# A change to a kernel

A Trainium2 kernel in raw Bass. Each change is traced through the code before it is run; then its result is given, and at the end why.

## The inputs

From the reference program:

~~~python
D_MODEL = 1024
BATCH = 1
SEQ = 256
DEPTH = 2
CHUNK = 64
N_MIXERS = 2
CONV_WIDTH = 31
HGRN_EXPAND = 128
HGRN_HEADS = D_MODEL // HGRN_EXPAND
HEAD_K = HGRN_EXPAND
HEAD_V = D_MODEL // HGRN_HEADS
FFN_DIM = 2816
N_EXPERTS = 8
TOP_K = 2
EXPERT_DIM = 3584
N_EVEN = (DEPTH + 1) // 2
N_ODD = DEPTH // 2
EPS = 1e-6
kernel_name = "hybrid_conformer_hgrn2_moe_trunk"
_drawn_inputs = setup_inputs
def setup_inputs(seed: int = 0) -> dict:
    key = jax.random.key(seed)
    ks = jax.random.split(key, 24)
    d, f32 = D_MODEL, jnp.float32
    def nrm(k, shape, fan_in, scale=1.0):
        return jax.random.normal(k, shape, f32) * (scale * fan_in ** -0.5)
    def gain(k, shape):
        return 1.0 + 0.05 * jax.random.normal(k, shape, f32)
    def bias(k, shape):
        return 0.02 * jax.random.normal(k, shape, f32)
    return {
        "x": jax.random.normal(ks[0], (BATCH, SEQ, d), f32),
        "norm_g": gain(ks[1], (DEPTH, 4, d)),
        "conv_w_in": nrm(ks[2], (N_EVEN, d, 2 * d), d),
        "conv_b_in": bias(ks[3], (N_EVEN, 2 * d)),
        "conv_dw_w": nrm(ks[4], (N_EVEN, CONV_WIDTH, d), CONV_WIDTH),
        "conv_dw_b": bias(ks[5], (N_EVEN, d)),
        "conv_ln_g": gain(ks[6], (N_EVEN, d)),
        "conv_ln_b": bias(ks[7], (N_EVEN, d)),
        "conv_w_out": nrm(ks[8], (N_EVEN, d, d), d),
        "conv_b_out": bias(ks[9], (N_EVEN, d)),
        "hgrn_w_in": nrm(ks[10], (N_ODD, d, 4 * d), d),
        "hgrn_lower_bounds": 0.5 * jax.random.normal(ks[11], (DEPTH, d), f32),
        "hgrn_norm_g": gain(ks[12], (N_ODD, HEAD_V)),
        "hgrn_w_out": nrm(ks[13], (N_ODD, d, d), d),
        "ffn_w_gu": nrm(ks[14], (N_EVEN, d, 2 * FFN_DIM), d),
        "ffn_w_down": nrm(ks[15], (N_EVEN, FFN_DIM, d), FFN_DIM),
        "moe_router": nrm(ks[16], (N_ODD, d, N_EXPERTS), d),
        "moe_w_gu": nrm(ks[17], (N_ODD, N_EXPERTS, d, 2 * EXPERT_DIM), d),
        "moe_w_down": nrm(ks[18], (N_ODD, N_EXPERTS, EXPERT_DIM, d), EXPERT_DIM),
    }
def setup_inputs(seed=0):
    import zlib
    import numpy as np
    out = dict(_drawn_inputs(seed))
    spreads = {}
    factors = {}
    for name, (base, spread) in spreads.items():
        noise = np.random.default_rng([zlib.crc32(name.encode()), seed]).standard_normal(out[name].shape)
        drawn = base * np.exp(spread * noise) if base else spread * noise
        out[name] = __import__('jax').numpy.asarray(drawn.astype(out[name].dtype))
    for name, factor in factors.items():
        out[name] = (out[name] * factor).astype(out[name].dtype)
    return out
~~~

## The kernel

This version passes the check below. Parts that the changes do not touch are left out, as marked.

~~~python
from contextlib import ExitStack
import concourse.bass as bass
from concourse import mybir
F32 = mybir.dt.float32
F32R = mybir.dt.float32r
I32 = mybir.dt.int32
U32 = mybir.dt.uint32
ACT = mybir.ActivationFunctionType
ALU = mybir.AluOpType
AX = mybir.AxisListType
P = 128
EPS = 1e-6
BANK = 512
PIECE = 2048
SCATTER_BANKS = (3, 4, 7, 2)
RAW_RING = 6
SPLIT_RING = 3
def trunk(nc, x, norm_g, conv_w_in, conv_b_in, conv_dw_w, conv_dw_b, conv_ln_g, conv_ln_b,
          conv_w_out, conv_b_out, hgrn_w_in, hgrn_lower_bounds, hgrn_norm_g, hgrn_w_out,
          ffn_w_gu, ffn_w_down, moe_router, moe_w_gu, moe_w_down, out):
    _, S, D = x.shape
    TT = S // P
    KT = D // P
    W = conv_dw_w.shape[1]
    FFN = ffn_w_down.shape[1]
    E = moe_router.shape[2]
    ED = moe_w_down.shape[2]
    HEADS = D // P
    HB = HEADS * TT
    FFN_CHUNK = 256
    FFN_STEPS = FFN // FFN_CHUNK
    MOE_CHUNK = 512
    MOE_STEPS = ED // MOE_CHUNK
# ... lines 34 to 36 left out
    CONV_IN = 0
    CONV_OUT = CONV_IN + 2 * D * KT * P // (P * PIECE)
    FFN0 = CONV_OUT + D * D // (P * PIECE)
    HGRN_QF = FFN0 + 3 * FFN_STEPS
    HGRN_VG = HGRN_QF + 2 * D * D // (P * PIECE)
    HGRN_OUT = HGRN_VG + 2 * D * D // (P * PIECE)
    MOE = HGRN_OUT + D * D // (P * PIECE)
    EXPERT_PIECES = 6 * MOE_STEPS
    EXPERT_TURNS = EXPERT_PIECES // RAW_RING
    with ExitStack() as ctx:
        def sb(name, shape, dt=F32):
            return ctx.enter_context(nc.sbuf_tensor(name, shape, dt))
        def sem(name):
            return ctx.enter_context(nc.semaphore(name))
        raw = sb("raw", [P, RAW_RING, PIECE])
        w_hi = sb("w_hi", [P, SPLIT_RING, PIECE], F32R)
        w_lo = sb("w_lo", [P, SPLIT_RING, PIECE], F32R)
        xt_hi = sb("xt_hi", [P, KT, S], F32R)
        xt_lo = sb("xt_lo", [P, KT, S], F32R)
# ... lines 56 to 58 left out
        row = sb("row", [P, 2, D])
        scratch = sb("scratch", [P, 17408])
        cols = sb("cols", [P, 376])
        ident = sb("ident", [P, P])
        ones = sb("ones", [P, P])
        before = sb("before", [P, P])
# ... lines 65 to 67 left out
        ssq = sb("ssq", [P, TT])
        var = sb("var", [P, HB])
        root = sb("root", [P, HB])
        rstd = sb("rstd", [P, HB])
        newton = sb("newton", [P, 2, HB])
# ... lines 73 to 89 left out
        eps = sb("eps", [P, 1])
        tick = sb("tick", [P, 1])
# ... lines 92 to 100 left out
        tok = Cut.take(TT * D).rearrange("p (t d) -> p t d", t=TT)
        junk = Cut.take(TT * D)
        Cut.at = 3 * TT * D
        biased = Cut.take(TT * D).rearrange("p (t d) -> p t d", t=TT)
# ... lines 105 to 126 left out
        ho = hq.rearrange("p (t d) -> p t d", t=TT)
        hsq = hk
        Cut.at = 0
        mx = Cut.take(TT * D).rearrange("p (t d) -> p t d", t=TT)
        Cut.take(TT * D)
        Cut.take(1024)
        acc = Cut.take(TT * D).rearrange("p (t d) -> p t d", t=TT)
# ... lines 134 to 138 left out
        psum = ctx.enter_context(nc.psum_tensor("psum", [P, 8, BANK], F32))
        LBD = hgrn_lower_bounds.shape[0]
        NG = 0
        B_IN = NG + 8 * KT
        DW_B = B_IN + 2 * KT
        LN_G = DW_B + KT
        LN_B = LN_G + KT
# ... lines 146 to 151 left out
        def tap_col(w, k):
            a, b = divmod(w, HALF_W)
# ... lines 154 to 159 stand in the diff
        piece_used = sem("piece_used")
        x_loaded = sem("x_loaded")
        rows_loaded = sem("rows_loaded")
        small_loaded = sem("small_loaded")
        row_loaded = [sem(f"row_loaded{i}") for i in range(2)]
        row_used = [sem(f"row_used{i}") for i in range(2)]
        consts_ready = sem("consts_ready")
# ... lines 167 to 172 left out
        squares_ready = sem("squares_ready")
        gained = sem("gained")
        tile_done = sem("tile_done")
# ... lines 176 to 178 left out
        root_ready = sem("root_ready")
        normed = sem("normed")
        turned = sem("turned")
        turn_hi = sem("turn_hi")
        turn_lo = sem("turn_lo")
        source_ready = sem("source_ready")
        residual_ready = sem("residual_ready")
# ... lines 186 to 195 left out
        conv_lo = sem("conv_lo")
# ... lines 197 to 243 left out
        out_stored = sem("out_stored")
        block = ctx.enter_context(nc.Block())
        def bank(i, n=1):
            return psum[:, i:i + n, :].rearrange("p b c -> p (b c)")
        @block.sync
        def _(sp):
            def load(p, parts, turns=0):
                if p >= RAW_RING:
                    sp.wait_ge(lo_ready, turns * RAW_RING + (p - RAW_RING + 1))
                for dst, src in parts:
                    sp.dma_start(dst, src).then_inc(raw_loaded[p % RAW_RING], 32 // len(parts))
            def by_channel(p, w, k0, c0, c1=None):
                r = w.rearrange("(k p) n -> p k n", p=P)[:, k0:k0 + 4, :]
                d = raw[:, p % RAW_RING, :].rearrange("p (k n) -> p k n", k=4)
                if c1 is None:
                    return [(d, r[:, :, bass.ds(c0, 512)])]
                return [(d[:, :, 0:256], r[:, :, bass.ds(c0, 256)]), (d[:, :, 256:512], r[:, :, bass.ds(c1, 256)])]
# ... lines 261 to 267 stand in the diff
                (DW_B, LN_G, conv_dw_b.rearrange("l (k c) -> (l k) c", c=P)),
                (LN_G, LN_B, conv_ln_g.rearrange("l (k c) -> (l k) c", c=P)),
# ... lines 270 to 272 left out
            for a, b, src in first_group:
                sp.dma_start(prow[a:b, 0, :], src).then_inc(rows_loaded, 16)
# ... lines 275 to 323 left out
            sp.wait_ge(tables_ready, 1)
            jobs = sp.value_load(jobs_n[0:1, 0:1], min_val=E, max_val=JOBS)
# ... lines 326 to 334 stand in the diff
            nc.gpsimd.memset(ones[:], 1.0).then_inc(consts_ready, 1)
            nc.gpsimd.iota(slot_i[:], pattern=[[1, P]], base=0, channel_multiplier=0)
# ... lines 337 to 355 left out
        def _(pe):
            mm = nc.tensor.matmul
            def wait_hi(p, turns=0):
# ... lines 359 to 374 stand in the diff
                    wv = part[:, p % SPLIT_RING, :].rearrange("p (k n) -> p k n", k=4)
                    for kk in range(4):
                        for b in range(4):
                            for rhs in rhss:
                                first = kh == 0 and kk == 0 and b % 2 == 0 and part is w_hi and rhs is xt_hi
                                last = mm(psum[:, banks + b // 2, (b % 2) * S:(b % 2 + 1) * S],
                                          wv[:, kk, b * P:(b + 1) * P], rhs[:, 4 * kh + kk, :],
# ... lines 382 to 415 stand in the diff
            pe.wait_ge(rows_loaded, 8 * 16)
            n = (W - HALF_W) * KT
            nc.tensor.transpose(psum[:, 4, 0:ROWS0], prow[0:ROWS0, 0, :], ident[0:ROWS0, 0:ROWS0])
            nc.tensor.transpose(psum[:, 4, P:P + HALF_W * KT], prow[0:HALF_W * KT, 1, :],
                                ident[0:HALF_W * KT, 0:HALF_W * KT])
            nc.tensor.transpose(psum[:, 4, P + HALF_W * KT:P + HALF_W * KT + n], prow[0:n, 2, :],
                                ident[0:n, 0:n]).then_inc(cols_turned, 1)
# ... lines 423 to 429 left out
            def channel_sum(k):
                if k in PE_CONV:
                    pe.wait_ge(tensor_conv_done, PE_CONV.index(k) + 1)
# ... lines 433 to 445 stand in the diff
            conv_taps(1)
            for k in range(4):
                channel_sum(k)
            conv_taps(2)
            for k in range(4, KT):
                last = channel_sum(k)
            last.then_inc(mean_sum, 1)
            for k in range(KT):
# ... lines 454 to 463 stand in the diff
                    for t in range(TT):
                        last = nc.tensor.transpose(psum[:, 2, k * S + t * P:k * S + (t + 1) * P],
                                                   hid[:, t * 256 + k * P:t * 256 + (k + 1) * P], ident[:])
                last.then_inc(ffn_turned, 1)
            def ffn_hidden(k, t):
                return ht_hi[:, k * S + t * P:k * S + (t + 1) * P], ht_lo[:, k * S + t * P:k * S + (t + 1) * P]
# ... lines 470 to 483 stand in the diff
                for j in range(2):
# ... lines 485 to 493 stand in the diff
                for kh in range(2):
                    channel_out(HGRN_QF + 2 * c + kh, kh, 2 * (c % 2))
            def scores(n):
# ... lines 497 to 500 left out
                for b in range(HEADS if n == len(LEVELS) + 1 else HB):
# ... lines 502 to 513 left out
                    last = mm(out_b, keys, queries, start=True, stop=True)
                last.then_inc(level_scores, 1)
            pe.wait_ge(k_ready, 4)
            pe.wait_ge(q_ready, 4)
            for n in range(8):
# ... lines 519 to 525 stand in the diff
            scores(len(LEVELS) + 1)
            pe.wait_ge(level_taken, len(LEVELS) + 2)
            pe.wait_ge(vg_out, 4)
            for t in range(TT):
                for hd in range(HEADS):
                    o = psum[:, 4 + 2 * t + hd // 4, (hd % 4) * P:(hd % 4 + 1) * P]
                    b = (hd * TT + t) * P
                    if t:
                        mm(o, s_cross[:, hd * P:(hd + 1) * P], hv[:, hd * P:(hd + 1) * P], start=True, stop=False)
# ... lines 535 to 548 stand in the diff
                        last = mm(psum[:, 7, t * E:(t + 1) * E], a[:, k, t * P:(t + 1) * P], b[:, k, :],
                                  start=i == 0 and k == 0, stop=i == 2 and k == KT - 1)
            last.then_inc(logits_done, 1)
# ... lines 552 to 559 left out
            def moe_turn(n):
                pe.wait_ge(moe_hid, n + 2)
                for k in range(4):
                    last = nc.tensor.transpose(psum[:, 2, k * P:(k + 1) * P], hid[:, k * P:(k + 1) * P], ident[:])
                last.then_inc(moe_turned, 1)
            def slot_hidden(k0):
                return lambda k, t: (ht_hi[:, (k0 + k) * P:(k0 + k + 1) * P],
                                     ht_lo[:, (k0 + k) * P:(k0 + k + 1) * P])
# ... lines 568 to 580 stand in the diff
                    for t in range(TT):
                        last = mm(psum[:, 3 + k // 4, (k % 4) * P:(k % 4 + 1) * P], mx[:, t, k * P:(k + 1) * P],
                                  pick[:, t, :], start=t == 0, stop=t == TT - 1)
                    if k % 4 == 3:
                        last.then_inc(gathered, 1)
            def scatter(j):
                pe.wait_ge(y_ready, j + 1)
                pe.wait_ge(pick_t_ready, j + 1)
                for t in range(TT):
                    for half in range(2):
                        mm(psum[:, SCATTER_BANKS[2 * t + half], :], pick_t[:, t * P:(t + 1) * P],
                           ysb[:, half * BANK:(half + 1) * BANK], start=True, stop=True).then_inc(scattered, 1)
            gather(0)
            with pe.Fori(0, jobs) as j:
# ... lines 595 to 604 stand in the diff
                last.then_inc(pick_turned, 1)
                moe_step(j * MOE_STEPS, turns, True)
                with pe.Fori(1, MOE_STEPS - 1) as c:
                    moe_step(j * MOE_STEPS + c, turns + c)
                n = j * MOE_STEPS + (MOE_STEPS - 1)
                moe_turn(n)
# ... lines 611 to 617 stand in the diff
        def _(act):
            fn = nc.scalar.activation
            warmed = [0]
            def hi(p, turns=0):
                act.wait_ge(raw_loaded[p % RAW_RING], turns * 32 + 32 * (p // RAW_RING + 1))
                if p >= SPLIT_RING:
                    act.wait_ge(piece_used, turns * RAW_RING + (p - SPLIT_RING + 1))
                fn(w_hi[:, p % SPLIT_RING, :], raw[:, p % RAW_RING, :], ACT.Copy).then_inc(hi_ready, 1)
            def load_table(func):
                fn(warm[:, warmed[0]:warmed[0] + 1], ones[:, 0:1], func)
# ... lines 628 to 670 stand in the diff
                for w in taps:
# ... lines 672 to 674 left out
                    fn(diag[:, w, :], ident[:], ACT.Copy, scale=cols[:, col:col + 1]).then_inc(diag_ready, 1)
            def gate_sigmoid(c):
# ... lines 677 to 679 left out
                for b in range(2):
                    k = 2 * c + b
                    fn(conv_sig[:, 2 * (c % 2) + b, :], psum[:, 2 * (c % 2) + 1, b * S:(b + 1) * S], ACT.Sigmoid,
                       bias=cols[:, B_IN + KT + k:B_IN + KT + k + 1]).then_inc(glu_sig, 1)
            def take_conv(i):
                k = PE_CONV[i]
                act.wait_ge(diag_used, W * (i + 1))
                fn(conv_y[:, k, :], psum[:, 6 + i % 2, 0:S], ACT.Identity,
                   bias=cols[:, DW_B + k:DW_B + k + 1]).then_inc(tensor_conv_done, 1)
# ... lines 689 to 715 left out
            for k in range(KT):
                act.wait_ge(conv_scaled, k + 1)
                fn(conv_sq[:, k, :], conv_y[:, k, :], ACT.Silu, scale=cols[:, LN_G + k:LN_G + k + 1],
                   bias=cols[:, LN_B + k:LN_B + k + 1]).then_inc(conv_act, 1)
                if k % 2:
                    act.wait_ge(conv_act, k + 1)
                    fn(xt_hi[:, k - 1:k + 1, :], conv_sq[:, k - 1:k + 1, :], ACT.Copy).then_inc(conv_hi, 1)
# ... lines 723 to 732 stand in the diff
            def ffn_act(c, p):
                fn(act_sb.rearrange("p (t n) -> p t n", t=TT), psum[:, 0:TT, 0:FFN_CHUNK], ACT.Silu).then_inc(
                    ffn_silu, 1)
            def ffn_round(c):
                act.wait_ge(ffn_turned, c + 1)
                fn(ht_hi[:], bank(2), ACT.Copy).then_inc(ffn_ht_hi, 1)
# ... lines 739 to 752 left out
            hi(HGRN_QF)
# ... lines 754 to 762 stand in the diff
            for c in range(4):
                used(HGRN_QF + 2 * c + 1)
                fn(hk[:, c * 512:(c + 1) * 512], bank(2 * (c % 2) + 1), ACT.Sigmoid).then_inc(qf_sig, 1)
                fn(hq[:, c * 512:(c + 1) * 512], bank(2 * (c % 2)), ACT.Sigmoid).then_inc(qf_sig, 1)
# ... lines 767 to 791 left out
            fn(hog, hog, ACT.Silu).then_inc(og_ready, 1)
            for t in range(TT):
                act.wait_ge(o_proj, t + 1)
                fn(hsq[:, t * D:(t + 1) * D], bank(4 + 2 * t, 2), ACT.Square).then_inc(o_squared, 1)
            load_table(ACT.Sqrt)
            for t in range(TT):
# ... lines 798 to 811 stand in the diff
            jobs = act.value_load(jobs_n[0:1, 0:1], min_val=E, max_val=JOBS)
            def moe_act(n, p, turns):
                act.wait_ge(piece_used, turns * RAW_RING + (p + 1))
                act.wait_ge(moe_hid, n + 1)
                fn(act_sb, bank(0), ACT.Silu).then_inc(moe_silu, 1)
# ... lines 817 to 837 left out
            with act.Fori(0, jobs) as j:
# ... lines 839 to 852 left out
                for p in range(2):
                    hi(MOE + 4 + p, turns + (MOE_STEPS - 1))
                moe_round(n + (MOE_STEPS - 1))
# ... lines 856 to 862 stand in the diff
            steps = [0]
            def step(ins):
                steps[0] += 1
                ins.then_inc(dve_step, 1)
                dve.wait_ge(dve_step, steps[0])
            def lo(p, turns=0):
                dve.wait_ge(hi_ready, turns * RAW_RING + (p + 1))
                v.tensor_tensor(w_lo[:, p % SPLIT_RING, :], raw[:, p % RAW_RING, :],
                                w_hi[:, p % SPLIT_RING, :].bitcast(F32), ALU.subtract).then_inc(lo_ready, 1)
            def inverse_root(r, va, ro, nw):
                step(v.reciprocal(ro, ro))
# ... lines 874 to 925 stand in the diff
            UNROLL = 6
            def glu(c):
                for b in range(2):
                    k = 2 * c + b
                    dve.wait_ge(glu_sig, k + 1)
                    ins = v.scalar_tensor_tensor(
# ... lines 932 to 984 left out
            for k in range(KT):
                v.scalar_tensor_tensor(out=conv_y[:, k, :], in0=conv_y[:, k, :], scalar=-0.5, in1=conv_r,
                                       op0=ALU.mult, op1=ALU.mult).then_inc(conv_scaled, 1)
            for n in range(4):
                dve.wait_ge(conv_hi, n + 1)
                pair = slice(2 * n, 2 * n + 2)
                v.tensor_tensor(xt_lo[:, pair, :], conv_sq[:, pair, :], xt_hi[:, pair, :].bitcast(F32),
                                ALU.subtract).then_inc(conv_lo, 1)
            lo(CONV_OUT + 3)
# ... lines 994 to 1014 stand in the diff
            step(v.tensor_tensor(lb_c[:, 0, :], lb_t[:, 3, :], lb_t[:, 5, :], ALU.mult))
            step(v.tensor_scalar(lb_c[:, 1, :], lb_c[:, 0, :], -1.0, 1.0, ALU.mult, ALU.add))
# ... lines 1017 to 1042 left out
            lo(HGRN_QF - 1)
            ffn_mult(FFN_STEPS - 1)
# ... lines 1045 to 1053 stand in the diff
                part = slice(c * 512, (c + 1) * 512)
                dve.wait_ge(qf_sig, 2 * c + 1)
                for k in (2 * c, 2 * c + 1):
                    one = slice(k * S, (k + 1) * S)
                    ins = v.tensor_scalar(lev[0][:, one], hk[:, one], lb_c[:, 1, k:k + 1], lb_c[:, 0, k:k + 1],
# ... lines 1059 to 1133 left out
            for t in range(TT):
                one = slice(t * HEADS, (t + 1) * HEADS)
# ... lines 1136 to 1140 left out
            for t in range(TT):
                one = slice(t * HEADS, (t + 1) * HEADS)
# ... lines 1143 to 1145 left out
                inverse_root(rstd[:, one], var[:, one], root[:, one], newton[:, 0, one])
                scale = rstd[:, one].rearrange("p (b a) -> p b a", a=1).to_broadcast([P, HEADS, P])
# ... lines 1148 to 1163 stand in the diff
            v.tensor_tensor(router_lo[:], router[:], router_hi[:].bitcast(F32), ALU.subtract).then_inc(router_split, 1)
# ... lines 1165 to 1171 stand in the diff
                step(v.max(top[:, t, :], logits[:, t, :]))
                step(v.max_index(top_i[:, t, :], top[:, t, :], logits[:, t, :]))
            step(v.tensor_copy(top_f[:], top_i[:]))
            v.tensor_tensor(weight[:, 0, :], top[:, :, 1], top[:, :, 0], ALU.subtract).then_inc(gate_arg, 1)
# ... lines 1176 to 1242 left out
            with dve.Fori(0, jobs) as j:
# ... lines 1244 to 1256 left out
                moe_rest(n + (MOE_STEPS - 1))
                gather_rest(j + 1)
# ... lines 1259 to 1265 stand in the diff
def kernel(**inputs):
    import numpy as np
# ... lines 1268 to 1279 left out
~~~

## The check

Each version is built for the chip and then run in the instruction-level simulator with its race detector on. The run must end, and the outputs must be finite and agree with the reference within bounds. A version can fail by a data race, a semaphore race, a deadlock, NaN or inf, wrong values, a read of memory that it has not written, or a refusal by the build. The simulator fills memory that was never written with NaN and refuses most reads of bytes that still belong to an earlier tile. The race detector takes semaphore waits and drains, with what follows from them, as order. Queue order serves between TensorE's matmuls and transposes, except in the row-tile case below; on another engine it does not order a compute instruction's write after an earlier compute instruction's read, whatever the distance. It also counts as data races, when nothing orders them, two engines on one PSUM bank and 32-partition quadrant, reads included; two matmuls from different row tiles of one tiling mode into one bank and quadrant; and two Pool instructions in which different Q7 cores both read or both write the same 16 partitions, the cores being counted from each operand's start partition. A wait on an engine's compute instruction covers its earlier compute instructions. Most reads of SBUF or PSUM bytes last written under another tensor's name are refused, padding included.

## Change 1, to the kernel above

~~~diff
--- before.py
+++ after.py
@@ -154,6 +154,10 @@
             return TAPS + a * (HALF_W * KT) + b * KT + k
         def group_bank(n):
             return 4 + 2 * (n % 2)
+        def norm_no(n, t, pre):
+            if n < 0:
+                return t
+            return TT + 2 * TT * n + (t if n == 3 else 2 * t + pre)
         raw_loaded = [sem(f"raw_loaded{i}") for i in range(RAW_RING)]
         hi_ready = sem("hi_ready")
         lo_ready = sem("lo_ready")
@@ -261,7 +265,8 @@
             def by_row(p, w, r0):
                 d = raw[:, p % RAW_RING, :].rearrange("p (k n) -> p k n", k=2)
                 return [(d, w[bass.ds(r0, 2 * P), :].rearrange("(k p) n -> p k n", p=P))]
-            sp.dma_start(h[:], x[0].rearrange("(t p) d -> p t d", p=P)).then_inc(x_loaded, 16)
+            for t in range(TT):
+                sp.dma_start(h[:, t, :], x[0, t * P:(t + 1) * P, :]).then_inc(x_loaded, 16)
             first_group = [
                 (0, B_IN, norm_g.rearrange("l n (k c) -> (l n k) c", c=P)),
                 (B_IN, DW_B, conv_b_in.rearrange("l (k c) -> (l k) c", c=P)),
@@ -326,9 +331,10 @@
             with sp.If(jobs > E):
                 with sp.Fori(0, E) as e:
                     expert(e, (e + E) * EXPERT_TURNS)
-            sp.wait_ge(residual_ready, 4 * TT)
-            sp.dma_start(out[0].rearrange("(t p) d -> p t d", p=P), h[:]).then_inc(out_stored, 16)
-            sp.wait_ge(out_stored, 16)
+            for t in range(TT):
+                sp.wait_ge(residual_ready, 3 * TT + t + 1)
+                sp.dma_start(out[0, t * P:(t + 1) * P, :], h[:, t, :]).then_inc(out_stored, 16)
+            sp.wait_ge(out_stored, TT * 16)
         @block.gpsimd
         def _(pool):
             nc.gpsimd.memset(eps[:], EPS)
@@ -359,16 +365,15 @@
                 pe.wait_ge(hi_ready, turns * RAW_RING + (p + 1))
             def wait_lo(p, turns=0):
                 pe.wait_ge(lo_ready, turns * RAW_RING + (p + 1))
-            def turn(n, src):
-                for t in range(TT):
-                    pe.wait_ge(normed, TT * n + t + 1)
-                    for k in range(KT):
-                        last = nc.tensor.transpose(psum[:, k // 2, (k % 2) * S + t * P:(k % 2) * S + (t + 1) * P],
-                                                   src[:, t, k * P:(k + 1) * P], ident[:])
-                        if k % 2 and t:
-                            last.then_inc(turned, 1)
-            def half_turned(n, kh):
-                pe.wait_ge(turn_lo, 4 * n + 2 * kh + 2)
+            def turn(n, t, src):
+                pe.wait_ge(normed, TT * n + t + 1)
+                for k in range(KT):
+                    last = nc.tensor.transpose(psum[:, 2 * t + k // 4, (k % 4) * P:(k % 4 + 1) * P],
+                                               src[:, t, k * P:(k + 1) * P], ident[:])
+                    if k % 4 == 3:
+                        last.then_inc(turned, 1)
+            def tile_turned(n, t):
+                pe.wait_ge(turn_lo, 4 * n + 2 * t + 2)
             def channel_out(p, kh, banks):
                 for part, rhss in ((w_hi, (xt_hi, xt_lo)), (w_lo, (xt_hi,))):
                     (wait_hi if part is w_hi else wait_lo)(p)
@@ -382,34 +387,38 @@
                                           start=first, stop=kh == 1 and kk == 3 and part is w_lo,
                                           skip_group_check=True)
                 last.then_inc(piece_used, 1)
-            def token_cols(p, kh, banks, tiles, turns=0):
+            def token_cols(p, kh, banks, tiles, turns=0, signal=piece_used):
                 for part, lhss in ((w_hi, (xt_hi, xt_lo)), (w_lo, (xt_hi,))):
                     (wait_hi if part is w_hi else wait_lo)(p, turns)
                     wv = part[:, p % SPLIT_RING, :].rearrange("p (k n) -> p k n", k=4)
                     for kk in range(4):
-                        for t in range(tiles):
+                        for t in tiles:
                             for lhs in lhss:
                                 last = mm(psum[:, banks[t], :], lhs[:, 4 * kh + kk, t * P:(t + 1) * P], wv[:, kk, :],
                                           start=kh == 0 and kk == 0 and part is w_hi and lhs is xt_hi,
                                           stop=kh == 1 and kk == 3 and part is w_lo)
-                last.then_inc(piece_used, 1)
-            def token_rows(p, operands, banks, tiles, first, final, turns=0):
-                split = final and tiles == 2
-                for group in ((0,), (1,)) if split else (range(tiles),):
-                    for part in (w_hi, w_lo):
-                        (wait_hi if part is w_hi else wait_lo)(p, turns)
-                        wv = part[:, p % SPLIT_RING, :].rearrange("p (k n) -> p k n", k=2)
-                        for kk in range(2):
-                            for t in group:
-                                for i, lhs in enumerate(operands(kk, t)[:2 if part is w_hi else 1]):
-                                    for half in range(2):
-                                        last = mm(psum[:, banks + 2 * t + half, :], lhs,
-                                                  wv[:, kk, half * BANK:(half + 1) * BANK],
-                                                  start=first and kk == 0 and part is w_hi and i == 0,
-                                                  stop=final and kk == 1 and part is w_lo)
-                    if split and 0 in group:
-                        last.then_inc(tile_done, 1)
-                last.then_inc(piece_used, 1)
+                if signal is not None:
+                    last.then_inc(signal, 1)
+            def token_rows(p, operands, banks, tiles, first, final, turns=0, signal=piece_used):
+                for part in (w_hi, w_lo):
+                    (wait_hi if part is w_hi else wait_lo)(p, turns)
+                    wv = part[:, p % SPLIT_RING, :].rearrange("p (k n) -> p k n", k=2)
+                    for kk in range(2):
+                        for t in tiles:
+                            for i, lhs in enumerate(operands(kk, t)[:2 if part is w_hi else 1]):
+                                for half in range(2):
+                                    last = mm(psum[:, banks + 2 * t + half, :], lhs,
+                                              wv[:, kk, half * BANK:(half + 1) * BANK],
+                                              start=first and kk == 0 and part is w_hi and i == 0,
+                                              stop=final and kk == 1 and part is w_lo)
+                if signal is not None:
+                    last.then_inc(signal, 1)
+            both = tuple(range(TT))
+            def last_rows(p0, n0, count):
+                for t in both:
+                    for n in range(count):
+                        done = piece_used if t else (tile_done if n == count - 1 else None)
+                        token_rows(p0 + n0 + n, from_xt(2 * (n0 + n)), 4, (t,), False, n == count - 1, signal=done)
             def from_xt(k0):
                 return lambda k, t: (xt_hi[:, k0 + k, t * P:(t + 1) * P], xt_lo[:, k0 + k, t * P:(t + 1) * P])
             pe.wait_ge(consts_ready, 4)
@@ -433,13 +442,14 @@
                 else:
                     pe.wait_ge(conv_done, DVE_CONV.index(k) + 1)
                 return mm(psum[:, 4, 0:S], ones[:], conv_y[:, k, :], start=k == 0, stop=k == KT - 1)
-            turn(0, tok)
+            for t in both:
+                turn(0, t, tok)
             for c in range(4):
                 if c >= 2:
                     pe.wait_ge(glu_out, c - 1)
                 for kh in range(2):
                     if c == 0:
-                        half_turned(0, 1)
+                        tile_turned(0, 1)
                     channel_out(CONV_IN + 2 * c + kh, kh, 2 * (c % 2))
                 if c == 2:
                     conv_taps(0)
@@ -454,10 +464,11 @@
                 pe.wait_ge(conv_squared, k + 1)
                 last = mm(psum[:, 5, 0:S], ones[:], conv_sq[:, k, :], start=k == 0, stop=k == KT - 1)
             last.then_inc(var_sum, 1)
-            for n in range(4):
+            for n in range(2):
                 pe.wait_ge(conv_lo, n + 1)
-                token_rows(CONV_OUT + n, from_xt(2 * n), 4, TT, n == 0, n == 3)
-            turn(1, tok)
+                token_rows(CONV_OUT + n, from_xt(2 * n), 4, both, n == 0, False)
+            pe.wait_ge(conv_lo, 4)
+            last_rows(CONV_OUT, 2, 2)
             def ffn_turn(c):
                 pe.wait_ge(ffn_hid, c + 1)
                 for k in range(2):
@@ -470,14 +481,19 @@
             def ffn_step(j, c, i, opens=False):
                 p = FFN0 + 2 + 3 * j
                 pe.wait_ge(ffn_hid, c + 1)
-                token_cols(p, 0, (0, 1), TT, i)
+                token_cols(p, 0, (0, 1), both, i)
                 ffn_turn(c)
-                token_cols(p + 1, 1, (0, 1), TT, i)
+                token_cols(p + 1, 1, (0, 1), both, i)
                 pe.wait_ge(ffn_ht_lo, c + 1)
-                token_rows(p + 2, ffn_hidden, 4, TT, opens, False, i)
-            half_turned(1, 1)
+                token_rows(p + 2, ffn_hidden, 4, both, opens, False, i)
+            turn(1, 0, tok)
+            tile_turned(1, 0)
+            token_cols(FFN0, 0, (0, 1), (0,), signal=None)
+            turn(1, 1, tok)
+            token_cols(FFN0 + 1, 1, (0, 1), (0,), signal=None)
+            tile_turned(1, 1)
             for kh in range(2):
-                token_cols(FFN0 + kh, kh, (0, 1), TT)
+                token_cols(FFN0 + kh, kh, (0, 1), (1,))
             for j in range(2):
                 ffn_step(j, j, 0, j == 0)
             with pe.Fori(1, FFN_STEPS // 2) as i:
@@ -485,9 +501,11 @@
                     ffn_step(j, i * 2 + j, i)
             ffn_turn(FFN_STEPS - 1)
             pe.wait_ge(ffn_ht_lo, FFN_STEPS)
-            token_rows(HGRN_QF - 1, ffn_hidden, 4, TT, False, True)
-            turn(2, tok)
-            half_turned(2, 1)
+            for t in both:
+                token_rows(HGRN_QF - 1, ffn_hidden, 4, (t,), False, True, signal=piece_used if t else tile_done)
+            for t in both:
+                turn(2, t, tok)
+            tile_turned(2, 1)
             for c in range(4):
                 if c >= 2:
                     pe.wait_ge(q_ready, c - 1)
@@ -519,7 +537,7 @@
                 c, kh = divmod(n, 2)
                 if c >= 2:
                     pe.wait_ge(vg_out, c - 1)
-                token_cols(HGRN_VG + n, kh, (2 * (c % 2), 2 * (c % 2) + 1), TT)
+                token_cols(HGRN_VG + n, kh, (2 * (c % 2), 2 * (c % 2) + 1), both)
                 if n:
                     scores(n - 1)
             scores(len(LEVELS))
@@ -535,14 +553,20 @@
                     last = mm(o, s_same[:, b:b + P], hv[:, t * D + hd * P:t * D + (hd + 1) * P],
                               start=t == 0, stop=True)
                 last.then_inc(o_proj, 1)
-            turn(3, ho)
-            for n in range(4):
-                half_turned(3, n // 2)
-                token_rows(HGRN_OUT + n, from_xt(2 * n), 4, TT, n == 0, n == 3)
-            turn(4, mx)
-            half_turned(4, 1)
+            turn(3, 0, ho)
+            tile_turned(3, 0)
+            token_rows(HGRN_OUT, from_xt(0), 4, (0,), True, False, signal=None)
+            turn(3, 1, ho)
+            token_rows(HGRN_OUT + 1, from_xt(2), 4, (0,), False, False, signal=None)
+            tile_turned(3, 1)
+            for n in range(2):
+                token_rows(HGRN_OUT + n, from_xt(2 * n), 4, (1,), n == 0, False)
+            last_rows(HGRN_OUT, 2, 2)
+            for t in both:
+                turn(4, t, mx)
             pe.wait_ge(router_split, 1)
-            for t in range(TT):
+            for t in both:
+                tile_turned(4, t)
                 ops = ((xt_hi, router_hi), (xt_lo, router_hi), (xt_hi, router_lo))
                 for i, (a, b) in enumerate(ops):
                     for k in range(KT):
@@ -568,13 +592,13 @@
             def moe_step(n, turns, opens=False):
                 pe.wait_ge(moe_silu, n + 1)
                 for kh in range(2):
-                    token_cols(MOE + 4 + kh, kh, (0,), 1, turns)
+                    token_cols(MOE + 4 + kh, kh, (0,), (0,), turns)
                 moe_turn(n)
                 for kh in range(2):
-                    token_cols(MOE + 6 + kh, kh, (1,), 1, turns)
+                    token_cols(MOE + 6 + kh, kh, (1,), (0,), turns)
                 pe.wait_ge(moe_ht_lo, n + 1)
                 for kk in range(2):
-                    token_rows(MOE + 8 + kk, slot_hidden(2 * kk), 5, 1, opens and kk == 0, False, turns)
+                    token_rows(MOE + 8 + kk, slot_hidden(2 * kk), 5, (0,), opens and kk == 0, False, turns)
             def gather(j):
                 pe.wait_ge(pick_ready, j + 1)
                 for k in range(KT):
@@ -595,10 +619,10 @@
                 turns = j * EXPERT_TURNS
                 pe.wait_ge(xg_lo, j * 2 + 2)
                 for kh in range(2):
-                    token_cols(MOE + kh, kh, (0,), 1, turns)
+                    token_cols(MOE + kh, kh, (0,), (0,), turns)
                 scatter(j)
                 for kh in range(2):
-                    token_cols(MOE + 2 + kh, kh, (1,), 1, turns)
+                    token_cols(MOE + 2 + kh, kh, (1,), (0,), turns)
                 pe.wait_ge(acc_added, j * 4 + 5)
                 for t in range(TT):
                     last = nc.tensor.transpose(psum[:, 7, t * P:(t + 1) * P], pick[:, t, :], ident[:])
@@ -611,7 +635,7 @@
                 gather(j + 1)
                 pe.wait_ge(moe_ht_lo, n + 1)
                 for kk in range(2):
-                    token_rows(MOE + 4 + kk, slot_hidden(2 * kk), 5, 1, False, kk == 1, turns + (MOE_STEPS - 1))
+                    token_rows(MOE + 4 + kk, slot_hidden(2 * kk), 5, (0,), False, kk == 1, turns + (MOE_STEPS - 1))
             pe.wait_ge(xg_lo, jobs * 2 + 2)
             scatter(jobs)
         @block.scalar
@@ -628,43 +652,45 @@
                 warmed[0] += 1
             def squares(t, src):
                 fn(junk[:, t * D:(t + 1) * D], src, ACT.Square, accum_out=ssq[:, t:t + 1]).then_inc(squares_ready, 1)
-            def row_root(count):
-                act.wait_ge(squares_ready, TT * (count + 1))
-                fn(root[:, 0:TT], ssq[:], ACT.Sqrt, scale=1.0 / D, bias=eps[:]).then_inc(root_ready, 1)
-            def post_root(n, source, count):
+            def row_root(n, t, pre):
+                act.wait_ge(squares_ready, norm_no(n, t, pre) + 1)
+                fn(root[:, t:t + 1], ssq[:, t:t + 1], ACT.Sqrt, scale=1.0 / D, bias=eps[:]).then_inc(root_ready, 1)
+            def norm_roots(n, source):
                 for t in range(TT):
                     if n == 0:
                         act.wait_ge(source_ready, t + 1)
                     elif n < 3:
                         act.wait_ge(tile_done, n + 1) if t == 0 else used((0, HGRN_QF - 1, MOE - 1)[n])
                     squares(t, source(t))
-                row_root(count)
-            def pre_root(n, count):
-                for t in range(TT):
-                    act.wait_ge(residual_ready, TT * n + t + 1)
-                    squares(t, h[:, t, :])
-                row_root(count)
-            def turn_hi_part(n, gain):
-                for b in range(4):
-                    act.wait_ge(turned, 4 * n + b + 1)
+                    row_root(n, t, 0)
+                    if n < 3:
+                        act.wait_ge(residual_ready, TT * n + t + 1)
+                        squares(t, h[:, t, :])
+                        row_root(n, t, 1)
+            def turn_hi_part(n, t, gain):
+                for kh in range(2):
+                    act.wait_ge(turned, 4 * n + 2 * t + kh + 1)
+                    tokens = slice(t * P, (t + 1) * P)
                     if gain is None:
-                        fn(xt_hi[:, 2 * b:2 * b + 2, :], bank(b).rearrange("p (k s) -> p k s", k=2),
-                           ACT.Copy).then_inc(turn_hi, 2)
+                        fn(xt_hi[:, 4 * kh:4 * kh + 4, tokens], bank(2 * t + kh).rearrange("p (k s) -> p k s", k=4),
+                           ACT.Copy).then_inc(turn_hi, 4)
                     else:
-                        for k in (2 * b, 2 * b + 1):
-                            fn(xt_hi[:, k, :], psum[:, b, (k % 2) * S:(k % 2 + 1) * S], ACT.Copy,
+                        for k in range(4 * kh, 4 * kh + 4):
+                            fn(xt_hi[:, k, tokens], psum[:, 2 * t + kh, (k % 4) * P:(k % 4 + 1) * P], ACT.Copy,
                                scale=cols[:, gain + k:gain + k + 1]).then_inc(turn_hi, 1)
             def used(p):
                 act.wait_ge(piece_used, p + 1)
             act.wait_ge(consts_ready, 4)
             load_table(ACT.Sqrt)
-            act.wait_ge(x_loaded, 16)
-            for t in range(TT):
+            for t in range(TT):
+                act.wait_ge(x_loaded, 16 * (t + 1))
                 squares(t, h[:, t, :])
-            row_root(0)
+                row_root(-1, t, 1)
+            hi(0)
             act.wait_ge(cols_ready, 1)
-            turn_hi_part(0, NG)
-            for p in range(3):
+            for t in range(TT):
+                turn_hi_part(0, t, NG)
+            for p in range(1, 3):
                 hi(p)
             load_table(ACT.Sigmoid)
             def build_diag(i, taps=range(W)):
@@ -723,10 +749,10 @@
             hi(CONV_OUT + 3)
             hi(FFN0)
             load_table(ACT.Sqrt)
-            post_root(0, lambda t: biased[:, t, :], 1)
-            pre_root(0, 2)
-            turn_hi_part(1, NG + 2 * KT)
+            norm_roots(0, lambda t: biased[:, t, :])
+            turn_hi_part(1, 0, NG + 2 * KT)
             hi(FFN0 + 1)
+            turn_hi_part(1, 1, NG + 2 * KT)
             act.wait_ge(lb_arg, 1)
             fn(lb_t[:, 2:4, :], lb_t[:, 0:2, :], ACT.Exp).then_inc(lb_exp, 1)
             load_table(ACT.Silu)
@@ -754,9 +780,9 @@
             ffn_round(FFN_STEPS - 1)
             hi(HGRN_QF + 1)
             load_table(ACT.Sqrt)
-            post_root(1, lambda t: bank(4 + 2 * t, 2), 3)
-            pre_root(1, 4)
-            turn_hi_part(2, NG + 4 * KT)
+            norm_roots(1, lambda t: bank(4 + 2 * t, 2))
+            for t in range(TT):
+                turn_hi_part(2, t, NG + 4 * KT)
             load_table(ACT.Sigmoid)
             hi(HGRN_QF + 2)
             hi(HGRN_QF + 3)
@@ -798,14 +824,15 @@
                 act.wait_ge(variance_ready, 2 + t)
                 one = slice(t * HEADS, (t + 1) * HEADS)
                 fn(root[:, one], var[:, one], ACT.Sqrt).then_inc(head_root, 1)
-            turn_hi_part(3, None)
+            for t in range(TT):
+                turn_hi_part(3, t, None)
             hi(HGRN_OUT + 3)
             load_table(ACT.Sqrt)
-            post_root(2, lambda t: bank(4 + 2 * t, 2), 5)
-            pre_root(2, 6)
+            norm_roots(2, lambda t: bank(4 + 2 * t, 2))
             act.wait_ge(small_loaded, 16)
             fn(router_hi[:], router[:], ACT.Copy).then_inc(router_hi_ready, 1)
-            turn_hi_part(4, None)
+            for t in range(TT):
+                turn_hi_part(4, t, None)
             act.wait_ge(gate_arg, 1)
             fn(weight[:, 1, :], weight[:, 0, :], ACT.Exp).then_inc(gate_exp, 1)
             act.wait_ge(tables_ready, 1)
@@ -856,7 +883,7 @@
                 gather_round(j + 1)
             take_output(jobs)
             act.wait_ge(moe_done, 1)
-            post_root(3, lambda t: acc[:, t, :], 7)
+            norm_roots(3, lambda t: acc[:, t, :])
         @block.vector
         def _(dve):
             v = nc.vector
@@ -874,52 +901,52 @@
                 step(v.tensor_tensor(nw, ro, ro, ALU.mult))
                 step(v.tensor_tensor(nw, nw, va, ALU.mult))
                 step(v.scalar_tensor_tensor(out=r, in0=nw, scalar=-3.0, in1=ro, op0=ALU.add, op1=ALU.mult))
-            def row_variance(count):
-                dve.wait_ge(squares_ready, TT * (count + 1))
-                step(v.tensor_scalar(var[:, 0:TT], ssq[:], 1.0 / D, EPS, ALU.mult, ALU.add))
-            def row_factor(count):
-                dve.wait_ge(root_ready, count + 1)
-                inverse_root(rstd[:, 0:TT], var[:, 0:TT], root[:, 0:TT], newton[:, 0, 0:TT])
-            def pre_norm(count):
-                row_variance(count)
-                row_factor(count)
-                for t in range(TT):
-                    v.tensor_scalar(tok[:, t, :], h[:, t, :], rstd[:, t:t + 1], -0.5, ALU.mult,
-                                    ALU.mult).then_inc(normed, 1)
-            def post_norm(src, n, count):
+            def row_factor(n, t, pre):
+                one = slice(t, t + 1)
+                dve.wait_ge(squares_ready, norm_no(n, t, pre) + 1)
+                step(v.tensor_scalar(var[:, one], ssq[:, one], 1.0 / D, EPS, ALU.mult, ALU.add))
+                dve.wait_ge(root_ready, norm_no(n, t, pre) + 1)
+                inverse_root(rstd[:, one], var[:, one], root[:, one], newton[:, 0, one])
+            def pre_norm(n, t):
+                row_factor(n, t, 1)
+                v.tensor_scalar(tok[:, t, :], h[:, t, :], rstd[:, t:t + 1], -0.5, ALU.mult, ALU.mult).then_inc(
+                    normed, 1)
+            def post_norm(n, t, src):
                 dve.wait_ge(row_loaded[1], 16 * (n + 1))
-                for t in range(TT):
-                    dve.wait_ge(squares_ready, TT * count + t + 1)
-                    v.scalar_tensor_tensor(out=tok[:, t, :], in0=src(t), scalar=-0.5, in1=row[:, 1, :],
-                                           op0=ALU.mult, op1=ALU.mult).then_inc(gained, 1)
-                row_variance(count)
-                row_factor(count)
-                for t in range(TT):
-                    dve.wait_ge(gained, TT * n + t + 1)
-                    v.scalar_tensor_tensor(out=h[:, t, :], in0=tok[:, t, :], scalar=rstd[:, t:t + 1],
-                                           in1=h[:, t, :], op0=ALU.mult, op1=ALU.add).then_inc(residual_ready, 1)
-                v.memset(tick[:], 0.0).then_inc(row_used[1], 1)
-                dve.wait_ge(residual_ready, TT * (n + 1))
-            def turn_lo_part(n, gain):
-                for b in range(4):
+                dve.wait_ge(squares_ready, norm_no(n, t, 0) + 1)
+                v.scalar_tensor_tensor(out=tok[:, t, :], in0=src, scalar=-0.5, in1=row[:, 1, :],
+                                       op0=ALU.mult, op1=ALU.mult).then_inc(gained, 1)
+                row_factor(n, t, 0)
+                dve.wait_ge(gained, TT * n + t + 1)
+                v.scalar_tensor_tensor(out=h[:, t, :], in0=tok[:, t, :], scalar=rstd[:, t:t + 1],
+                                       in1=h[:, t, :], op0=ALU.mult, op1=ALU.add).then_inc(residual_ready, 1)
+                if t == TT - 1:
+                    v.memset(tick[:], 0.0).then_inc(row_used[1], 1)
+                dve.wait_ge(residual_ready, TT * n + t + 1)
+            def turn_lo_part(n, t, gain):
+                tokens = slice(t * P, (t + 1) * P)
+                for kh in range(2):
+                    dve.wait_ge(turn_hi, 4 * (4 * n + 2 * t + kh + 1))
+                    four = slice(4 * kh, 4 * kh + 4)
                     if gain is None:
-                        dve.wait_ge(turn_hi, KT * n + 2 * b + 2)
-                        v.tensor_tensor(xt_lo[:, 2 * b:2 * b + 2, :], bank(b).rearrange("p (k s) -> p k s", k=2),
-                                        xt_hi[:, 2 * b:2 * b + 2, :].bitcast(F32), ALU.subtract).then_inc(turn_lo, 1)
+                        ins = v.tensor_tensor(xt_lo[:, four, tokens],
+                                              bank(2 * t + kh).rearrange("p (k s) -> p k s", k=4),
+                                              xt_hi[:, four, tokens].bitcast(F32), ALU.subtract)
                     else:
-                        dve.wait_ge(turn_hi, KT * n + 2 * b + 2)
-                        for k in (2 * b, 2 * b + 1):
+                        for k in range(4 * kh, 4 * kh + 4):
                             ins = v.scalar_tensor_tensor(
-                                out=xt_lo[:, k, :], in0=psum[:, b, (k % 2) * S:(k % 2 + 1) * S],
-                                scalar=cols[:, gain + k:gain + k + 1], in1=xt_hi[:, k, :].bitcast(F32),
+                                out=xt_lo[:, k, tokens], in0=psum[:, 2 * t + kh, (k % 4) * P:(k % 4 + 1) * P],
+                                scalar=cols[:, gain + k:gain + k + 1], in1=xt_hi[:, k, tokens].bitcast(F32),
                                 op0=ALU.mult, op1=ALU.subtract)
-                        ins.then_inc(turn_lo, 1)
-            pre_norm(0)
+                    ins.then_inc(turn_lo, 1)
+            for t in range(TT):
+                pre_norm(-1, t)
             dve.wait_ge(cols_turned, 1)
             v.tensor_copy(cols[:, 0:ROWS0], psum[:, 4, 0:ROWS0])
             v.tensor_copy(cols[:, TAPS:TAPS + W * KT], psum[:, 4, P:P + W * KT]).then_inc(cols_ready, 1)
             dve.wait_ge(cols_ready, 1)
-            turn_lo_part(0, NG)
+            for t in range(TT):
+                turn_lo_part(0, t, NG)
             for p in range(3):
                 lo(p)
             step(v.memset(conv_u[:, :, 0:W - 1], 0.0))
@@ -994,21 +1021,20 @@
             lo(FFN0)
             dve.wait_ge(row_loaded[0], 16)
             for t in range(TT):
-                if t == 0:
-                    dve.wait_ge(tile_done, 1)
-                else:
-                    dve.wait_ge(piece_used, CONV_OUT + 4)
+                dve.wait_ge(tile_done, 1) if t == 0 else dve.wait_ge(piece_used, CONV_OUT + 4)
                 v.tensor_tensor(biased[:, t, :], bank(4 + 2 * t, 2), row[:, 0, :], ALU.add).then_inc(source_ready, 1)
-            dve.wait_ge(source_ready, TT)
-            v.memset(tick[:], 0.0).then_inc(row_used[0], 1)
-            post_norm(lambda t: biased[:, t, :], 0, 1)
-            pre_norm(2)
-            turn_lo_part(1, NG + 2 * KT)
+                dve.wait_ge(source_ready, t + 1)
+                if t:
+                    v.memset(tick[:], 0.0).then_inc(row_used[0], 1)
+                post_norm(0, t, biased[:, t, :])
+                pre_norm(0, t)
+            turn_lo_part(1, 0, NG + 2 * KT)
+            lo(FFN0 + 1)
+            turn_lo_part(1, 1, NG + 2 * KT)
             b0, b1 = cols[:, LB:LB + KT], cols[:, LB + KT:LB + 2 * KT]
             step(v.tensor_tensor(lb_t[:, 4, :], b0, b1, ALU.max))
             v.tensor_tensor(lb_t[:, 0, :], b0, lb_t[:, 4, :], ALU.subtract)
             v.tensor_tensor(lb_t[:, 1, :], b1, lb_t[:, 4, :], ALU.subtract).then_inc(lb_arg, 1)
-            lo(FFN0 + 1)
             dve.wait_ge(lb_exp, 1)
             step(v.tensor_tensor(lb_t[:, 4, :], lb_t[:, 2, :], lb_t[:, 3, :], ALU.add))
             step(v.reciprocal(lb_t[:, 5, :], lb_t[:, 4, :]))
@@ -1045,9 +1071,11 @@
             lo(HGRN_QF)
             ffn_rest(FFN_STEPS - 1)
             lo(HGRN_QF + 1)
-            post_norm(lambda t: bank(4 + 2 * t, 2), 1, 3)
-            pre_norm(4)
-            turn_lo_part(2, NG + 4 * KT)
+            for t in range(TT):
+                post_norm(1, t, bank(4 + 2 * t, 2))
+                pre_norm(1, t)
+            for t in range(TT):
+                turn_lo_part(2, t, NG + 4 * KT)
             lo(HGRN_QF + 2)
             lo(HGRN_QF + 3)
             for c in range(4):
@@ -1148,16 +1176,16 @@
                 step(v.tensor_tensor(hq[:, cut].rearrange(by_head, b=HEADS),
                                      bank(4 + 2 * t, 2).rearrange(by_head, b=HEADS), scale, ALU.mult))
                 v.tensor_tensor(hq[:, cut], hq[:, cut], hog[:, cut], ALU.mult).then_inc(normed, 1)
-            for p in (HGRN_OUT + 1, HGRN_OUT + 2):
-                lo(p)
-            turn_lo_part(3, None)
+            turn_lo_part(3, 0, None)
+            lo(HGRN_OUT + 1)
+            turn_lo_part(3, 1, None)
+            lo(HGRN_OUT + 2)
             lo(HGRN_OUT + 3)
-            post_norm(lambda t: bank(4 + 2 * t, 2), 2, 5)
-            row_variance(6)
-            row_factor(6)
-            step(v.tensor_scalar(rstd[:, 0:TT], rstd[:, 0:TT], -0.5, None, ALU.mult))
             dve.wait_ge(row_loaded[0], 48)
             for t in range(TT):
+                post_norm(2, t, bank(4 + 2 * t, 2))
+                row_factor(2, t, 1)
+                step(v.tensor_scalar(rstd[:, t:t + 1], rstd[:, t:t + 1], -0.5, None, ALU.mult))
                 v.scalar_tensor_tensor(out=mx[:, t, :], in0=h[:, t, :], scalar=rstd[:, t:t + 1],
                                        in1=row[:, 0, :], op0=ALU.mult, op1=ALU.mult).then_inc(normed, 1)
             dve.wait_ge(router_hi_ready, 1)
@@ -1165,7 +1193,8 @@
             v.memset(acc[:, :, :], 0.0).then_inc(acc_added, 1)
             v.memset(tick[:], 0.0).then_inc(moe_hid, 1)
             v.memset(pick_t, 0.0).then_inc(pick_t_ready, 1)
-            turn_lo_part(4, None)
+            for t in range(TT):
+                turn_lo_part(4, t, None)
             dve.wait_ge(logits_done, 1)
             step(v.tensor_copy(logits[:], psum[:, 7, 0:TT * E].rearrange("p (t e) -> p t e", t=TT)))
             for t in range(TT):
@@ -1259,7 +1288,8 @@
             add_output(jobs)
             v.memset(tick[:], 0.0).then_inc(moe_done, 1)
             dve.wait_ge(moe_done, 1)
-            post_norm(lambda t: acc[:, t, :], 3, 7)
+            for t in range(TT):
+                post_norm(3, t, acc[:, t, :])
 _INS = ["x", "norm_g", "conv_w_in", "conv_b_in", "conv_dw_w", "conv_dw_b", "conv_ln_g", "conv_ln_b", "conv_w_out",
         "conv_b_out", "hgrn_w_in", "hgrn_lower_bounds", "hgrn_norm_g", "hgrn_w_out", "ffn_w_gu", "ffn_w_down",
         "moe_router", "moe_w_gu", "moe_w_down"]
~~~

### Trace

1. The diff, hunk by hunk.
- `norm_no`: index arithmetic for norm counts.
- The load of `h` becomes two DMAs, one per tile, both on `x_loaded`.
- The store of `out` becomes two DMAs on `out_stored`, gated by `residual_ready`.
- `turn(n, t, src)`: tile t goes to banks 2t and 2t+1, with `turned` twice per tile. `tile_turned` waits on `turn_lo`.
- `token_cols` and `token_rows` take a tile tuple and an optional signal. `last_rows` is new.
- PE call sites for norms 0 to 4 and MoE are reordered or re-parameterised.
- ACT: `row_root`, `norm_roots` and `turn_hi_part` work per tile, `hi(0)` moves earlier, and the `x_loaded` waits are 16 then 32.
- DVE: `row_factor`, `pre_norm`, `post_norm` and `turn_lo_part` work per tile, and `lo(FFN0 + 1)` moves.

2. Norm counts. `squares_ready` rises once per `squares`: 2 at the start, then four per n for n=0..2 (post and pre for each tile), then 2. `norm_no(-1,1,1)+1` = 2. `norm_no(0,0,0)+1` = 3, (0,0,1) gives 4, (0,1,0) gives 5, (0,1,1) gives 6. For n=2 the last is 2+8+3+1 = 14, and for n=3 t=0 it is 2+12+0+1 = 15. `root_ready` has the same cadence. The counts agree.

3. Can ACT overwrite `ssq[:, t]` or `root[:, t]` before DVE has read the post values? The pre squares wait `residual_ready` ≥ TT*n+t+1. That increment is on the h update, which follows the steps reading `ssq` and `root`. The next norm's post is later still. Ordered.

4. Transposes. Per n, `turned` gains 4 and ACT waits 4n+2t+kh+1. `turn_hi` gains 16 per n with or without gain (two increments of 4 per tile, or eight of 1), and DVE waits 4*(4n+2t+kh+1): 4, 8, 12, 16 for n=0 and 20 at the start of n=1. `turn_lo` gains 4 per n, and `tile_turned(1,0)` waits 6, which is tile 0's second. Tile t occupies 4·128 = 512 columns per bank, exactly one bank. The `xt` slice of four k by 128 tokens matches `bank(...)` viewed with k=4.

5. Norm 1 on the PE. `turn(1,0)` writes banks 0 and 1, and `tile_turned(1,0)` closes both engines' reads of them. `token_cols(FFN0, ..., (0,))` then fills bank 0 while `turn(1,1)` uses banks 2 and 3, so the open group's bits in bank 0 are untouched. Bank 1 starts only after `tile_turned(1,1)`. Does `FFN0 + 1` for tile 0 deadlock? It needs `hi(FFN0 + 1)` and `lo(FFN0 + 1)`. Both stand after the tile 0 turn parts and before the tile 1 ones, and ACT's `piece_used` wait there is FFN0-1, met by `last_rows`. No cycle.

6. `last_rows(CONV_OUT, 2, 2)` holds pieces 10 and 11 (slots 1 and 2) through both tiles. `hi(FFN0)`, p=12 in slot 0, waits `piece_used` ≥ 10, given by the n<2 loop. Tile 0's end gives `tile_done` 1 and tile 1 gives `piece_used` 11 and 12. DVE reading banks 4 and 5 meets PE on 6 and 7, which are different banks. Clear.

7. HGRN out. `turn(3,0)` waits `normed` 7, after DVE has read banks 4 and 5 for tile 0, so `token_rows(HGRN_OUT, ..., (0,), True...)` may overwrite them. DVE may still read 6 and 7. Tile 1's group starts after `normed` 8 and `turn_lo` 16. `hi(HGRN_OUT + 3)` waits piece HGRN_OUT, signalled in tile 1's loop, which needs only pieces 0 and 1. Some of the `hi` calls before it are left out. Nothing printed closes a cycle.

8. `mx` shares bytes with `tok`. `mx[:, t]` is written after `residual_ready` is waited, hence after the read of `tok[:, t]`. The row tick for `row_used[1]` comes after `gained` was waited. `row_used[0]` follows `source_ready` 2. Ordered.

9. The output store. Each tile waits its own `residual_ready` (7, then 8), and the final wait is 32, the total of both DMAs. Only the full sum is awaited, so no ambiguity arises there.

10. The input load. SP issues `sp.dma_start(h[:, t, :], ...).then_inc(x_loaded, 16)` for t=0 and t=1 with no wait between them. ACT does `act.wait_ge(x_loaded, 16 * (t + 1))` and then `squares(t, h[:, t, :])`. Is value 16 proof that tile 0 landed? Each DMA adds its 16 as +1 from each of up to 16 engines that finish independently. The Trainium skill, in the DMA page on why a DMA increments by 16, states that two DMAs in flight sharing one semaphore can pass such a wait before the first has landed, and that completion is not FIFO per issuing engine. So 16 can be met partly or wholly by tile 1's increments.

11. Does another line close it? Before `squares(0, ...)` ACT waits only `consts_ready` 4, from Pool, and runs a table load. SP's next lines issue more loads. DVE's first read of `h` goes through `squares_ready`, which inherits the same doubtful wait. The previous single DMA had a total of 16, so its wait was unambiguous. The other printed loads take full totals (`rows_loaded` at 8*16) or per-slot semaphores (`raw_loaded[p % RAW_RING]`, reloaded only after `lo_ready`). Nothing closes the wait at 16.

12. Weighing. Counts, banks and piece order hold on the printed lines. The one open fault is the wait at `x_loaded` 16, reached at the head of the kernel on every schedule. Two unordered increments can meet it, which is a semaphore race. The same gap would also leave the read of `h[:, 0, :]` unordered, a data race, as the second reading. Failure by the semaphore race is forecast.

Verdict before the run: it fails with a semaphore race (chance of passing: 10 in 100).

### Result

The version failed with a semaphore race.

~~~text
SemaphoreRace: Activation (I-3240) waits for semaphore $109 x_loaded >= 16, which can be met by SP (I-52) (incremented it to 16) and also by SP (I-53) (incremented it to 32): on hardware the wait may pass after either.
~~~

## Trying a fix

Step 10 found this fault: SP's I-52 and I-53 load tiles 0 and 1 on one `x_loaded`, so either can satisfy Activation's I-3240 at 16. Each tile needs its own completion count. `out_stored` awaits only its full total and needs no repair.

~~~diff
--- before.py
+++ after.py
@@ -163,5 +163,5 @@
         lo_ready = sem("lo_ready")
         piece_used = sem("piece_used")
-        x_loaded = sem("x_loaded")
+        x_loaded = [sem(f"x_loaded{t}") for t in range(TT)]
         rows_loaded = sem("rows_loaded")
         small_loaded = sem("small_loaded")
@@ -267,5 +267,5 @@
                 return [(d, w[bass.ds(r0, 2 * P), :].rearrange("(k p) n -> p k n", p=P))]
             for t in range(TT):
-                sp.dma_start(h[:, t, :], x[0, t * P:(t + 1) * P, :]).then_inc(x_loaded, 16)
+                sp.dma_start(h[:, t, :], x[0, t * P:(t + 1) * P, :]).then_inc(x_loaded[t], 16)
             first_group = [
                 (0, B_IN, norm_g.rearrange("l n (k c) -> (l n k) c", c=P)),
@@ -684,5 +684,5 @@
             load_table(ACT.Sqrt)
             for t in range(TT):
-                act.wait_ge(x_loaded, 16 * (t + 1))
+                act.wait_ge(x_loaded[t], 16)
                 squares(t, h[:, t, :])
                 row_root(-1, t, 1)
~~~

Each wait at 16 now needs the full total of the one DMA that fills the tile read next, and `squares_ready` carries that order to DVE. The patch costs one more semaphore, and a left-out use of `x_loaded` would break the build. The first fault may also have hidden another in the per-tile norms or the piece order near `HGRN_OUT`, but the printed counts and banks agree, so a pass is likely. Chance of passing: 86 in 100.

The patched version passed the check.

The run confirms that each wait at 16 now has one source and that no fault shows behind the first; the patched version was not run on a chip. The patch cures the fault: the two loads stay separate and unordered, and ACT can still start on tile 0 before tile 1 has landed. It gives up no part of the change and costs one more semaphore. No other printed place needs the same repair.

## Why change 1 failed

By the message and the Trainium skill's DMA page, a DMA's 16 is a sum of increments from engines that finish independently, so with two DMAs in flight on one semaphore a threshold below the full total does not say which landed. Before the change a single DMA loaded `h` and gave the whole 16. By the same page a chip could be harmed: `squares(0, ...)` could read rows of `h` that have not landed (not run).

The trace in hindsight. The forecast was right. Step 10 decided it, and step 11 rightly found no other line that closes the wait. Step 11 says "The other printed loads take full totals (`rows_loaded` at 8*16) or per-slot semaphores". The row loads are of the second kind, `row_loaded` being a list of two, but the waits for them take running totals, for example `dve.wait_ge(row_loaded[1], 16 * (n + 1))`, with n from 0 to 3. What orders those loads is in left-out lines. The counts of steps 2, 4 and 9 hold on recount. Step 7 rests partly on left-out `hi` calls, as it says. The patched version keeps the rest of the change and passed, so the result leaves no fault in the matters of steps 3, 5, 6 and 8 that the check could see.

To carry over. When one DMA is split into several that share a semaphore, check each wait below the full total: unless something orders the DMAs, a partial count does not say which one landed. Wait for the full total, order the DMAs, or give each its own semaphore.
